# A change to a kernel

A Trainium2 kernel in Tile. Each change is traced through the code before it is run; then its result is given, and at the end why.

## The inputs

From the reference program:

~~~python
D_MODEL = 1024
BATCH = 1
SEQ = 1024
DEPTH = 1
DEC_BATCH = 1
DEC_SEQ = 32
PAST_LEN = 256
CHUNK = 64
GLA_HEADS = 4
GLA_DK = 64
GLA_DV = 128
GLA_LR = 16
GLA_GATE_TAU = 16.0
GDN_HEADS = 4
GDN_DK = 128
GDN_DV = 128
CONV_W = 4
GLA_QK = GLA_HEADS * GLA_DK
GLA_V = GLA_HEADS * GLA_DV
GDN_QK = GDN_HEADS * GDN_DK
GDN_V = GDN_HEADS * GDN_DV
GDN_QKV = 2 * GDN_QK + GDN_V
D_MIX = GLA_V + GDN_V
IN_SIZES = (GLA_QK, GLA_QK, GLA_V, GLA_LR, GLA_V, GDN_QKV, GDN_HEADS, GDN_HEADS, GDN_V)
N_IN = GLA_QK * 2 + GLA_V * 2 + GLA_LR + GDN_QKV + 2 * GDN_HEADS + GDN_V
PEER_HEADS = 8
PEER_QDIM = 256
PEER_HALF = PEER_QDIM // 2
N_KEYS = 128
N_EXPERTS = N_KEYS * N_KEYS
PEER_TOPK = 16
PEER_BLOCK = 256
NORM_EPS = 1e-6
kernel_name = "hymba_gla_gdn_peer_stream_step"
_drawn_inputs = setup_inputs
def setup_inputs(seed: int = 0) -> dict:
    key = jax.random.key(seed)
    ks = jax.random.split(key, 24)
    f32 = jnp.float32
    nrm = lambda k, shape, scale: jax.random.normal(k, shape, f32) * scale
    dt = jnp.exp(jax.random.uniform(ks[12], (DEPTH, GDN_HEADS), f32, math.log(1e-3), math.log(1e-1)))
    return {
        "x_prompt": nrm(ks[0], (BATCH, SEQ, D_MODEL), 1.0),
        "x_sample": nrm(ks[1], (DEC_BATCH, DEC_SEQ, D_MODEL), 1.0),
        "state_gla": nrm(ks[2], (DEPTH, DEC_BATCH, GLA_HEADS, GLA_DK, GLA_DV), 0.1),
        "state_gdn": nrm(ks[3], (DEPTH, DEC_BATCH, GDN_HEADS, GDN_DK, GDN_DV), 0.1),
        "state_gdn_conv": nrm(ks[4], (DEPTH, DEC_BATCH, CONV_W - 1, GDN_QKV), 1.0),
        "norm_mix_w": 1.0 + nrm(ks[5], (DEPTH, D_MODEL), 0.02),
        "w_in": nrm(ks[6], (DEPTH, D_MODEL, N_IN), D_MODEL ** -0.5),
        "gla_w_gk2": nrm(ks[7], (DEPTH, GLA_LR, GLA_QK), GLA_LR ** -0.5),
        "gla_b_gk": nrm(ks[8], (DEPTH, GLA_QK), 0.1),
        "gla_norm_w": 1.0 + nrm(ks[9], (DEPTH, GLA_DV), 0.02),
        "gdn_conv_w": nrm(ks[10], (DEPTH, CONV_W, GDN_QKV), CONV_W ** -0.5),
        "gdn_a_log": jnp.log(jax.random.uniform(ks[11], (DEPTH, GDN_HEADS), f32, 1.0, 16.0)),
        "gdn_dt_bias": jnp.log(jnp.expm1(dt)),
        "gdn_norm_w": 1.0 + nrm(ks[13], (DEPTH, GDN_DV), 0.02),
        "w_out": nrm(ks[14], (DEPTH, D_MIX, D_MODEL), D_MIX ** -0.5),
        "norm_ffn_w": 1.0 + nrm(ks[15], (DEPTH, D_MODEL), 0.02),
        "peer_wq": nrm(ks[16], (DEPTH, D_MODEL, PEER_HEADS * PEER_QDIM), D_MODEL ** -0.5),
        "peer_k1": nrm(ks[17], (DEPTH, PEER_HEADS, N_KEYS, PEER_HALF), PEER_HALF ** -0.5),
        "peer_k2": nrm(ks[18], (DEPTH, PEER_HEADS, N_KEYS, PEER_HALF), PEER_HALF ** -0.5),
        "peer_u": nrm(ks[19], (DEPTH, N_EXPERTS, D_MODEL), D_MODEL ** -0.5),
        "peer_v": nrm(ks[20], (DEPTH, N_EXPERTS, D_MODEL), D_MODEL ** -0.5),
        "norm_final_w": 1.0 + nrm(ks[21], (D_MODEL,), 0.02),
    }
def setup_inputs(seed=0):
    import zlib
    import numpy as np
    out = dict(_drawn_inputs(seed))
    spreads = {}
    factors = {'gla_norm_w': 6.87,
     'gdn_norm_w': 7.304,
     'norm_ffn_w': 8.0,
     'peer_wq': 4.343,
     'peer_k1': 4.385,
     'peer_k2': 4.439,
     'peer_u': 4.698,
     'peer_v': 4.214,
     'norm_final_w': 2.745}
    for name, (base, spread) in spreads.items():
        noise = np.random.default_rng([zlib.crc32(name.encode()), seed]).standard_normal(out[name].shape)
        drawn = base * np.exp(spread * noise) if base else spread * noise
        out[name] = __import__('jax').numpy.asarray(drawn.astype(out[name].dtype))
    for name, factor in factors.items():
        out[name] = (out[name] * factor).astype(out[name].dtype)
    return out
~~~

## The kernel

This version passes the check below. Parts that the changes do not touch are left out, as marked.

~~~python
from contextlib import ExitStack
from itertools import chain
import numpy as np
import concourse.bass as bass
import concourse.tile as tile
from concourse import mybir
from concourse._compat import with_exitstack
from concourse.masks import make_identity
F32 = mybir.dt.float32
F32R = mybir.dt.float32r
I32 = mybir.dt.int32
U32 = mybir.dt.uint32
U8 = mybir.dt.uint8
U16 = mybir.dt.uint16
BF16 = mybir.dt.bfloat16
AF = mybir.ActivationFunctionType
ALU = mybir.AluOpType
AX = mybir.AxisListType
P = 128
D = 1024
KB = D // P
SEQ = 1024
DEC = 32
NT = SEQ // P
NTOK = SEQ + DEC
TILES = list(range(NT)) + ["S"]
EPS = 1e-6
NEG = -3.0e38
TOPK = 16
NCAND = 50
LENS = [16, 8, 5, 4, 3, 2, 2, 2]
OFFS = [0, 16, 24, 29, 33, 36, 38, 40, 42, 43, 44, 45, 46, 47, 48, 49]
PROJ = [[0, 1, "S"], [2, 3, 4], [5, 6, 7]]
GROUPS = [[0], [1, "S"], [2, 3], [4, 5], [6, 7]]
DENSE = [2, 3, 4, 5, "S"]
HALVES = [9, 8]
CB = 4
BY_SLOT = [1, 6, 7]
POOLED = [0, 1, 6, 7]
OB = 2
SB = {"s_w2k_128": 9, "s_w1k_256": 4, "s_w1k_64": 6, "s_qh": 2}
COMING = {1: [0, 1], 2: [2, 3]}
CP = 2
BGN = [0, 0, 14, 14, 14, 14, 14, 14, 14]
GMN = 1
GORD = [2, 3, "S", 4, 5]
GN = 3
WB = 2
WS = 0
UB = 3
VB = 5
NG = NT + 1 - len(DENSE)
WDB = 3
EARLY = [0]
SHARED = []
SH = 4
SP0 = 2
W2 = 10
TM = 4
GT = 32
def bc(ap, shape):
    return ap.to_broadcast(shape)
@with_exitstack
def layer_kernel(ctx: ExitStack, tc: tile.TileContext, A: dict):
    nc = tc.nc
    mm = nc.tensor.matmul
    const = ctx.enter_context(tc.tile_pool(name="const", bufs=1))
    dram = ctx.enter_context(tc.tile_pool(name="dram", bufs=1, space=bass.MemoryType.DRAM))
    psum = ctx.enter_context(tc.tile_pool(name="psum", bufs=1, space=bass.MemoryType.PSUM))
    gs = ctx.enter_context(tc.tile_pool(name="gs", bufs=1, side="right"))
    rctx = ExitStack()
    rt = rctx.enter_context(tc.tile_pool(name="rt", bufs=1))
    mctx = ExitStack()
    mc = mctx.enter_context(tc.tile_pool(name="mc", bufs=1))
    mx = mctx.enter_context(tc.tile_pool(name="mx", bufs=1))
    nbank = [0]
    def bank(name, stream=None):
        if stream is None:
            nbank[0] += 1
            stream = ("rt", "gla", "rt", "gla", "gdA", "gdB")[nbank[0] % 6]
        return psum.tile([P, 512], F32, name=name, tag=stream, bufs=1 if stream in ("gdA", "gdB") else 2)
    def mixer_tables():
        tc.keep_in_program_order(nc.scalar.preload_act_table_set("natural_log_exp_and_others"))
    mixer_tables()
    ident = const.tile([P, P], F32, name="ident")
    make_identity(nc, ident)
    ones = const.tile([P, P], F32, name="ones")
    nc.gpsimd.memset(ones, 1.0)
    eps = const.tile([P, 1], F32, name="eps")
    nc.vector.memset(eps, EPS)
    tri = mc.tile([P, P], F32, name="tri")
# ... lines 92 to 94 left out
    stc = mc.tile([P, P], F32, name="stc")
# ... lines 96 to 98 left out
    iota128 = const.tile([P, P], F32, name="iota128")
    nc.gpsimd.iota(iota128, pattern=[[1, P]], base=0, channel_multiplier=0,
                   allow_small_or_imprecise_dtypes=True)
    offs = const.tile([P, 15], F32, name="offs")
    for q in range(15):
        nc.gpsimd.memset(offs[:, q:q + 1], float(OFFS[q + 1]))
    noffs = const.tile([P, 15], F32, name="noffs")
    nc.vector.tensor_scalar(noffs, offs, -1.0, 1.0, op0=ALU.mult, op1=ALU.add)
    def row_bcast(name, src, n, pool):
        t = pool.tile([P, n], F32, name=name)
        nc.sync.dma_start(t, bass.AP(tensor=src.tensor, offset=src.offset, ap=[[0, P], [1, n]]))
        return t
    def ntok(t):
        return DEC if t == "S" else P
    xres, h2d, xdram = {}, {}, {}
    MD = sum(ntok(t) for t in DENSE)
    dcol = {t: i * P for i, t in enumerate(DENSE)}
    h2Td = dram.tile([P, KB, MD], F32, name="h2Td")
    where, d_sm, d_qk, d_cv, d_tm = {}, [], [], [], []
    for g, ts in enumerate(PROJ):
        for i, t in enumerate(ts):
            where[t] = g, i
        n = i * P + ntok(t)
        d_sm.append(dram.tile([64, n], F32, name=f"d_sm{g}"))
        d_qk.append(dram.tile([P, 4, n], F32, name=f"d_qk{g}"))
        d_cv.append(dram.tile([P, 12, n], F32, name=f"d_cv{g}"))
        d_tm.append(dram.tile([3, n, 512], F32, name=f"d_tm{g}"))
    gd = dram.tile([P, P // CB, MD // GT, CB * GT], F32, name="gd")
    def rms_scale(x, n, pool):
        ss = pool.tile([P, 1], F32, name="rs_ss", bufs=3)
        if pool.name == "rt":
            junk = rt.tile([P, D], BF16, name="rs_junk", tag="T")
        elif pool.name == "dv":
            junk = dn.tile([P, D], BF16, name="rs_junk", tag="w", bufs=2)
        else:
            junk = gp.tile([P, D], F32, name="rs_junk", tag="vg", bufs=VB)
        nc.scalar.activation(junk[:n], x, AF.Square, accum_out=ss[:n])
        return inverse_rms(ss, n, pool)
    def inverse_rms(ss, n, pool):
        r = pool.tile([P, 1], F32, name="rs_r", bufs=3)
        nc.scalar.activation(r[:n], ss[:n], AF.Ln, bias=eps[:n], scale=1.0 / D)
        nc.scalar.activation(r[:n], r[:n], AF.Exp, scale=-0.5)
        return r
    def transpose_rows(dst, off, src, n, halves=(0, 1), stream=None):
        for half in halves:
            p = bank("ptr", stream)
            for j in range(4):
                b = (half * 4 + j if len(halves) == 2 else j) * P
                nc.tensor.transpose(p[:, j * P:j * P + n], src[:n, b:b + P],
                                    ident[:n, :n])
            nc.scalar.copy(dst[:, half * 4:half * 4 + 4, off:off + n],
                           p.rearrange("p (j t) -> p j t", j=4)[:, :, :n])
    def col(t):
        return SEQ if t == "S" else t * P
    def split(hi, lo, x):
        nc.scalar.copy(hi, x)
        nc.vector.tensor_tensor(lo, x, hi.bitcast(F32), op=ALU.subtract)
        return hi, lo
    def mm3(out, a, b, first, last, **kw):
        mm(out, a[0], b[0], start=first, stop=False, **kw)
        mm(out, a[1], b[0], start=False, stop=False, **kw)
        mm(out, a[0], b[1], start=False, stop=last, **kw)
    aA, egA, nrA = [], [], []
    for g, ts in enumerate(PROJ):
        aA.append(mc.tile([P, len(ts), 4], F32, name=f"aA{g}"))
        egA.append(mc.tile([P, len(ts), 12], F32, name=f"egA{g}"))
        nrA.append(mc.tile([P, len(ts), 20], F32, name=f"nrA{g}"))
    def pieces(g):
        ts = PROJ[g]
        nf = sum(t != "S" for t in ts)
        return [(0, nf, P)] + [(nf, nf + 1, DEC)] * (nf < len(ts))
    def frame_gates(g, p1, smT, dtb, nexa):
        ni = len(PROJ[g])
        a, eg = aA[g], egA[g]
        sm = p1.tile([P, ni, 8], F32, name="sm")
# ... lines 174 to 176 left out
        for i0, i1, n in pieces(g):
            for i in range(i0, i1):
                nc.tensor.transpose(p[:n, i * 64:(i + 1) * 64], smT[:64, i * P:i * P + n], ident[:64, :64])
            nc.scalar.copy(sm[:n, i0:i1, :],
                           p[:n, 64 * i0:64 * i1].rearrange("p (i c) -> p i c", c=64)[:, :, 36:44])
        S3 = [P, ni, 4]
        x = p1.tile(S3, F32, name="gx")
        nc.vector.tensor_tensor(x, sm[:, :, 0:4], bc(dtb[:, None, :], S3), op=ALU.add)
        e = p1.tile(S3, F32, name="ge")
        nc.vector.scalar_tensor_tensor(e, x, -1.0, x, op0=ALU.mult, op1=ALU.min)
        nc.scalar.activation(e, e, AF.Exp)
        ib = p1.tile(S3, F32, name="ib")
        nc.scalar.activation(ib, sm[:, :, 4:8], AF.Exp, scale=-1.0)
        nc.scalar.activation(e, e, AF.Ln, bias=ones[:, 0:1])
        nc.vector.scalar_tensor_tensor(e, x, 0.0, e, op0=ALU.max, op1=ALU.add)
# ... lines 192 to 202 left out
    def frame_norms(g, p1, ss, ib):
        ni = len(PROJ[g])
        nr = nrA[g]
        for i0, i1, n in pieces(g):
            nc.vector.tensor_scalar(ss[:n, i0:i1], ss[:n, i0:i1], EPS, None, op0=ALU.add)
        ln = p1.tile([P, ni, 8], F32, name="lnn")
        nc.scalar.activation(ln, ss, AF.Ln)
        nc.scalar.activation(nr[:, :, 0:4], ln[:, :, 0:4], AF.Exp, scale=-0.5)
        nc.scalar.activation(nr[:, :, 8:12], ln[:, :, 4:8], AF.Exp, scale=0.5)
        nc.vector.tensor_scalar(nr[:, :, 0:4], nr[:, :, 0:4], 128 ** -0.5, None, op0=ALU.mult)
        nc.vector.tensor_tensor(nr[:, :, 4:8], nr[:, :, 0:4], nr[:, :, 0:4], op=ALU.mult)
# ... lines 214 to 217 left out
    def project(g):
        tiles = PROJ[g]
        ni = len(tiles)
        N = (ni - 1) * P + ntok(tiles[-1])
        first, last = g == 0, g == len(PROJ) - 1
        sample = tiles[-1] == "S"
        streams = ("pv", "pv", "gla", "gla", "rt", "gdA", "gdB") if first else ("pv",)
        turn = [0]
        def pbank(name):
            turn[0] += 1
            return bank(name, streams[turn[0] % len(streams)])
        xin = []
        for t in tiles:
            x = rt.tile([P, D], F32, name="x", tag="xr", bufs=2)
            nc.sync.dma_start(x[:ntok(t)], A["xs"] if t == "S" else A["xp"][t * P:(t + 1) * P, :])
            xin.append(x)
            if t == tiles[0]:
                nmix = rt.tile([P, D], F32, name="nmix", tag="wqb", bufs=4)
                nc.sync.dma_start(nmix, bass.AP(tensor=A["nmix"].tensor, offset=A["nmix"].offset, ap=[[0, P], [1, D]]))
        hh = p1.tile([P, KB, 3 * P], F32R, name="hh")
        hl = p1.tile([P, KB, 3 * P], F32R, name="hl")
        def chunk(src):
            w = p1.tile(list(src.shape), F32, name="w", bufs=WS) if WS else rt.tile(list(src.shape), F32, name="w", tag="wqb", bufs=4)
            nc.sync.dma_start(w, src)
            wh = p1.tile(list(src.shape), F32R, name="wh", tag="wh", bufs=WB)
            wl = p1.tile(list(src.shape), F32R, name="wl", tag="wl", bufs=WB)
            return split(wh, wl, w)
        for i, t in enumerate(tiles):
            n, x = ntok(t), xin[i]
            ss = p1.tile([P, 1], F32, name="ss", bufs=2)
            junk = rt.tile([P, D], BF16, name="rs_junk", tag="T")
            nc.scalar.activation(junk[:n], x[:n], AF.Square, accum_out=ss[:n])
            nc.scalar.activation(ss[:n], ss[:n], AF.Ln, bias=eps[:n], scale=1.0 / D)
            nc.scalar.activation(ss[:n], ss[:n], AF.Exp, scale=-0.5)
            nc.vector.scalar_tensor_tensor(x[:n], x[:n], ss[:n], nmix[:n], op0=ALU.mult, op1=ALU.mult)
            for half in range(2):
                p = pbank("ptr")
                for j in range(4):
                    b = (half * 4 + j) * P
                    nc.tensor.transpose(p[:, j * P:j * P + n], x[:n, b:b + P], ident[:n, :n])
                ks = slice(half * 4, half * 4 + 4)
                split(hh[:, ks, i * P:i * P + n], hl[:, ks, i * P:i * P + n],
                      p.rearrange("p (j t) -> p j t", j=4)[:, :, :n])
            yield None
        def by_channel(src):
            p = pbank("pcm")
            for kh in range(2):
                w = chunk(src[kh])
                for a, b in ((w[0], hh), (w[0], hl), (w[1], hh)):
                    for k in range(4):
                        mm(p[:, :N], a[:, k], b[:, kh * 4 + k, :N], start=b is hh and a is w[0] and kh + k == 0,
                           stop=a is w[1] and kh * 4 + k == KB - 1)
            return p
        def row_tile():
            return p1.tile([P, 3 * P], F32, name="row", bufs=2)
        if first:
            cw = pk["cw"] = p1.tile([P, 12, 4], F32, name="cw")
            nc.sync.dma_start(cw, A["convw"])
            pk["gw"] = p1.tile([P, 2, P], F32, name="gw")
            for i, nm in enumerate(("glanw", "gdnnw")):
                nc.sync.dma_start(pk["gw"][:, i, :],
                                    bass.AP(tensor=A[nm].tensor, offset=A[nm].offset, ap=[[0, P], [1, P]]))
            pk["hist"] = p1.tile([P, 12, 3], F32, name="hist")
            nc.vector.memset(pk["hist"], 0.0)
            pk["tails"] = p1.tile([P, 12, 3], F32, name="tails")
            nc.sync.dma_start(pk["tails"], A["sconv"])
            pk["dtb"] = row_bcast("dtb", A["dtb"], 4, p1)
            nexa = pk["nexa"] = row_bcast("nexa", A["alog"], 4, p1)
            nc.scalar.activation(nexa, nexa, AF.Exp)
            nc.vector.tensor_scalar(nexa, nexa, -1.0, None, op0=ALU.mult)
        cw, gw, hist, tails = pk["cw"], pk["gw"], pk["hist"], pk["tails"]
        p = by_channel(A["win_s"])
        row = row_tile()
        nc.scalar.copy(row[:64, :N], p[:64, :N])
        nc.sync.dma_start(d_sm[g], row[:64, :N])
        ib = frame_gates(g, p1, row, pk["dtb"], pk["nexa"])
        yield None
        ss = p1.tile([P, ni, 8], F32, name="ssn")
        if sample:
            nc.vector.memset(ss, 1.0)
        sqs = []
        def norms():
            b, sq = sqs.pop(0)
            pn = bank("pn", "rt")
            for i, t in enumerate(tiles):
                n, o = ntok(t), i * P + (3 if t == "S" else 0)
                mm(pn[:n, i:i + 1], sq[:, o:o + n], ones[:, 0:1], start=True, stop=True)
            for i0, i1, n in pieces(g):
                nc.scalar.copy(ss[:n, i0:i1, b], pn[:n, i0:i1])
            if b == 7:
                frame_norms(g, p1, ss, ib)
        for u in range(16):
            p = by_channel(A["win_c"][u])
            if len(sqs) > (0 if u < 12 else -1) and sqs:
                norms()
            if u < 4:
                row = row_tile()
                nc.scalar.activation(row[:, :N], p[:, :N], AF.Copy, scale=0.125 if u < 2 else 1.0)
                nc.sync.dma_start(d_qk[g][:, u, :], row[:, :N])
                yield None
                continue
            b = u - 4
            nf = N - DEC if sample else N
            L = N + 3 if sample else N
            ci = p1.tile([P, 3 * P + 3], F32, name="ci", bufs=1)
            nc.vector.tensor_copy(ci[:, 0:3], hist[:, b, :])
            nc.scalar.copy(ci[:, 3:3 + nf], p[:, :nf])
            nc.vector.tensor_copy(hist[:, b, :], ci[:, nf:nf + 3])
            if sample:
                nc.vector.tensor_copy(ci[:, nf + 3:nf + 6], tails[:, b, :])
                nc.scalar.copy(ci[:, nf + 6:L + 3], p[:, nf:N])
                nc.vector.tensor_copy(tails[:, b, :], ci[:, L:L + 3])
            row = row_tile()
            nc.scalar.activation(row[:, :L], ci[:, 0:L], AF.Copy, scale=cw[:, b, 0:1])
            for i in range(1, 4):
                nc.vector.scalar_tensor_tensor(row[:, :L], ci[:, i:i + L], cw[:, b, i:i + 1], row[:, :L],
                                               op0=ALU.mult, op1=ALU.add)
            nc.scalar.activation(row[:, :L], row[:, :L], AF.Silu)
            mixer_tables()
            if b < 8:
                sq = p1.tile([P, 3 * P], F32, name="sq", bufs=1)
                nc.scalar.activation(sq[:, :L], row[:, :L], AF.Square)
                sqs.append((b, sq))
            nc.sync.dma_start(d_cv[g][:, b, 0:nf], row[:, 0:nf])
            if sample:
                nc.sync.dma_start(d_cv[g][:, b, nf:], row[:, nf + 3:L])
            yield None
        for u in range(6):
            c, hf = divmod(u, 2)
            acc = [pbank("ptm") for _ in range((ni + 1) // 2)]
            ps = [acc[i // 2][:, (i % 2) * 256:(i % 2) * 256 + 256] for i in range(ni)]
            for kh in range(4):
                w = chunk(A["win_t"][u, kh])
                for ws, hs in ((w[0], (hh, hl)), (w[1], (hh,))):
                    for i, t in enumerate(tiles):
                        n = ntok(t)
                        for k in range(2):
                            for h in hs:
                                mm(ps[i][:n], h[:, kh * 2 + k, i * P:i * P + n], ws[:, k],
                                   start=kh == 0 and k == 0 and ws is w[0] and h is hh and i % 2 == 0,
                                   stop=ws is w[1] and kh * 2 + k == KB - 1, skip_group_check=True)
                yield None
            os = []
            for i, t in enumerate(tiles):
                n = ntok(t)
                o = p1.tile([P, 256], F32, name="o", bufs=OB)
                nc.scalar.activation(o[:n], ps[i][:n], AF.Silu if c else AF.Copy)
                os.append(o)
            if c:
                mixer_tables()
# ... lines 368 to 378 left out
    def inputs(t):
        n = ntok(t)
        g, c0 = where[t][0], where[t][1] * P
        sml = mtile(t, [64, n], "sml", bufs=2)
        nc.sync.dma_start(sml, d_sm[g][:, c0:c0 + n])
        nc.vector.memset(sml[32:33], 1.0)
        qk = mtile(t, [P, 4, n], "qk", bufs=2)
        nc.sync.dma_start(qk, d_qk[g][:, :, c0:c0 + n])
        cv = mtile(t, [P, 12, n], "cv", bufs=2)
        nc.sync.dma_start(cv, d_cv[g][:, :, c0:c0 + n])
        mixT[t] = rt.tile([P, KB, n], F32, name="mixT", tag="mixS" if t == "S" else "mixT", bufs=1 if t == "S" else 3)
        return gdn_free(t, cv), gla(t, qk, sml[:33])
    def by_token(t, c):
        n = ntok(t)
        g, c0 = where[t][0], where[t][1] * P
        x = mx.tile([P, 512], F32, name=f"tm{c}", tag="tm", bufs=TM)
        nc.sync.dma_start(x[:n], d_tm[g][c, c0:c0 + n, :])
        return x
    def mtile(t, shape, name, tag=None, bufs=1):
        if t != "S":
            return mx.tile(shape, F32, name=name, tag=tag or name, bufs=bufs)
        tag = "s_" + (f"{tag}_{int(np.prod(shape[1:]))}" if tag in ("w1k", "w2k") else name)
        return sp.tile(shape, F32, name=name, tag=tag, bufs=SB.get(tag, 1))
    def out_proj(tiles):
        for t in tiles:
            xres[t] = rt.tile([P, D], F32, name="xr", bufs=2)
            nc.sync.dma_start(xres[t][:ntok(t)], A["xs"] if t == "S" else A["xp"][t * P:(t + 1) * P, :])
        for half in range(8):
            w = rt.tile([P, KB, P], F32, name="wch", tag="wqb", bufs=4)
            nc.sync.dma_start(w, A["wout"][half])
            for t in tiles:
                n = ntok(t)
                p = bank("pwo", "rt")
                for kb in range(KB):
                    mm(p[:n, :P], mixT[t][:, kb, :], w[:, kb, :], start=(kb == 0), stop=(kb == KB - 1))
                xs = xres[t][:n, half * P:(half + 1) * P]
                nc.vector.tensor_tensor(xs, xs, p[:n, :P], op=ALU.add)
            yield None
        for t in tiles:
            n = ntok(t)
            xdram[t] = dram.tile([n, D], F32, name=f"xd_{t}")
            nc.sync.dma_start(xdram[t], xres[t][:n])
    def route(tiles):
        offs = {}
        N = 0
# ... lines 424 to 426 left out
        h2T = rt.tile([P, KB, N], F32, name="h2T", bufs=1)
        nffn = rt.tile([P, D], F32, name="nffn", tag="wqb", bufs=4)
        nc.sync.dma_start(nffn, bass.AP(tensor=A["nffn"].tensor, offset=A["nffn"].offset, ap=[[0, P], [1, D]]))
        for t in tiles:
# ... lines 431 to 437 left out
            else:
                h2d[t] = dram.tile([n, D], F32, name=f"h2d_{t}")
                nc.sync.dma_start(h2d[t], h2[:n])
        vt = {t: rt.tile([P, 16, 16], F32, name="vt", bufs=2) for t in tiles}
        it = {t: rt.tile([P, 16, 16], U16, name="it", bufs=2) for t in tiles}
        for b in range(16):
            w = rt.tile([P, KB + 1, P], F32, name="wqb", tag="wqb", bufs=4)
            nc.sync.dma_start(w, A["wq"][b])
            p = bank("pq", "rt")
            for kb in range(KB):
                mm(p[:, :N], w[:, kb, :], h2T[:, kb, :], start=(kb == 0), stop=(kb == KB - 1))
            qb = rt.tile([P, N], F32, name="qb", bufs=2)
            nc.scalar.copy(qb, p[:, :N])
            ps = bank("psc", "rt")
            for i, t in enumerate(tiles):
                n = ntok(t)
                mm(ps[:n, i * P:(i + 1) * P], qb[:, offs[t]:offs[t] + n], w[:, KB, :], start=True, stop=True)
            for i, t in enumerate(tiles):
                n = ntok(t)
                sc = rt.tile([P, P], F32, name="sc", bufs=2)
                nc.scalar.copy(sc[:n], ps[:n, i * P:(i + 1) * P])
                sc2 = rt.tile([P, P], F32, name="sc2", bufs=2)
# ... lines 460 to 470 left out
    def routing(tiles):
        yield from out_proj(tiles)
        yield from route(tiles)
    def gla(t, qk, glrT):
# ... lines 475 to 477 left out
        if t == "S":
            S = mtile(t, [P, 2, P], "s1_S", tag="w1k", bufs=8)
            nc.sync.dma_start(S, A["sgla"].rearrange("(c two) d e -> (two d) c e", two=2))
        else:
            S = S1["P"]
# ... lines 483 to 494 left out
        G = mtile(t, [P, 2, n], "G", tag="w1k", bufs=8)
# ... lines 496 to 509 left out
        att = mtile(t, [P, 4, n], "att", tag="att", bufs=1)
        nc.vector.memset(att, 0.0)
        for lv in range(-1, n.bit_length() - 1):
            if lv < 0:
                qh, kh = qk[:, 0:2], qk[:, 2:4]
            else:
                s = 1 << lv
                E = mtile(t, [P, 2, n], "E", tag="w1k", bufs=8)
# ... lines 518 to 524 left out
                kh = mtile(t, [P, 2, n], "kh", tag="w1k", bufs=8)
# ... lines 526 to 551 left out
        mix = head_norm(n, oh, None, g1, sp.tile([P, 512], F32, name="s_mix") if t == "S" else None)
# ... lines 553 to 563 left out
        transpose_rows(mixT[t], 0, mix, n, halves=[0], stream=st)
    def head_norm(n, o, rq, gate, mix=None):
        which = "A" if rq is None else "B"
        if mix is None:
            mix = mx.tile([P, 512], F32, name="mix")
        ss = mx.tile([P, 4], F32, name="hn_ss" + which, bufs=1)
        junk = mx.tile([P, P], F32, name="hn_junk" + which)
# ... lines 571 to 583 left out
    def gdn_free(t, cv):
# ... lines 585 to 602 left out
        LT = mtile(t, [P, 4, n], "LT", tag="w2k", bufs=W2)
# ... lines 604 to 610 left out
        QK = mtile(t, [P, 4, n], "QK", tag="w2k", bufs=W2)
        nc.vector.tensor_tensor(QK[:n], pq[:n, :4 * n].rearrange("p (h t) -> p h t", h=4), dec[:n], op=ALU.mult)
        def v3(p):
            return p[:n, :4 * n].rearrange("p (h t) -> p h t", h=4)
        X = mtile(t, [P, 4, n], "X", tag="w2k", bufs=W2)
        XT = mtile(t, [P, 4, n], "XT", tag="w2k", bufs=W2)
        idb = bc(ident[:n, None, :n], [n, 4, n])
        nlv = n.bit_length() - 1
        for lv in range(nlv):
            if lv == 0:
                ML = mtile(t, [P, 4, n], "ML", tag="w2k", bufs=W2)
# ... lines 622 to 635 left out
            def blk(x, half):
                return x.rearrange("p (b x) -> p b x", x=2 * s)[:, :, half * s:(half + 1) * s]
            def upd(x, p, half):
                xv = x[:n].rearrange("p h (b x) -> p (h b) x", x=2 * s)[:, :, half * s:(half + 1) * s]
                nc.vector.tensor_tensor(xv, xv, p[:n, :2 * n].rearrange("p (c x) -> p c x", x=s), op=ALU.subtract)
# ... lines 641 to 654 left out
    def gdn_state(t):
        n = ntok(t)
        if t == "S":
            S = mx.tile([P, 4, P], F32, name="s2_S", tag="w2k", bufs=W2)
            nc.sync.dma_start(S, A["sgdn"].rearrange("h d e -> d h e"))
        else:
            S = S2["P"]
# ... lines 662 to 668 left out
        kt = mx.tile(H4, F32, name="kt", tag="w2k", bufs=W2)
# ... lines 670 to 674 left out
        vy = mx.tile(H4, F32, name="vy", tag="w2k", bufs=W2)
# ... lines 676 to 686 left out
        py = bank("py", "gdB")
        for h in range(4):
            mm(py[:n, h * P:(h + 1) * P], XT[:n, h, :], ry[:n, h, :], start=True, stop=True)
        z = mx.tile(H4, F32, name="z", tag="w2k", bufs=W2)
        nc.vector.tensor_tensor(z[:n], py[:n].rearrange("p (h d) -> p h d", h=4), bc(nbr2[:n, :, None], [n, 4, P]),
                                op=ALU.mult)
        zd = mx.tile(H4, F32, name="zd", tag="w2k", bufs=W2)
# ... lines 694 to 698 left out
        o = mx.tile([P, 512], F32, name="od", tag="w2k", bufs=W2)
# ... lines 700 to 719 left out
        transpose_rows(mixT[t], 0, o, n, halves=[1], stream="gdB")
    def select(t, vt, it, h0=0, h1=8):
        n, H = ntok(t), h1 - h0
        hs = slice(h0, h1)
        v4 = vt.rearrange("p (h two) k -> p h two k", two=2)[:n, hs]
        i4 = it.rearrange("p (h two) k -> p h two k", two=2)[:n, hs]
        ca = rt.tile([P, 8, NCAND], F32, name="ca")
# ... lines 727 to 731 left out
        scv = rt.tile([P, 8, 16], F32, name="scv")
        pos = rt.tile([P, 8, 16], U16, name="pos")
        yield None
        for h in range(H):
            ca2 = rt.tile([P, NCAND], F32, name="ca2", bufs=2)
# ... lines 737 to 744 left out
        posf = rt.tile([P, 8, 16], F32, name="posf")[:n, :H]
        nc.vector.tensor_copy(posf, pos[:n, :H])
        S3 = [n, H, 16]
        M = rt.tile([P, 15, P], U8, name="M")[:n, :, :H * 16]
# ... lines 749 to 752 left out
        if h0 == 0:
            pool = rt if t in DENSE else gs
            picked[t] = [rt.tile([P, P], U16, name="i1", bufs=len(DENSE)), rt.tile([P, P], U16, name="i2", bufs=len(DENSE)),
                         pool.tile([P, P], F32, name="gate", bufs=len(DENSE) if t in DENSE else NG)]
        i1, i2, g3 = [x.rearrange("p (h k) -> p h k", h=8)[:n, hs] for x in picked[t][:3]]
        nc.scalar.copy(i1, bc(i4[:, :, 0, 0:1], S3))
        base = rt.tile([P, 8, 16], F32, name="base")[:n, :H]
# ... lines 760 to 766 left out
        nc.vector.tensor_tensor(base, posf, base, op=ALU.subtract)
        q2 = rt.tile([P, 8, 16], U16, name="q2")[:n, :H]
        nc.vector.scalar_tensor_tensor(q2, posf, float(OFFS[8]), base, op0=ALU.is_lt, op1=ALU.mult)
        T = rt.tile([P, 8, 16, 8], U16, name="T")[:n, :H]
        nc.scalar.copy(T, bc(i4[:, :, 1, None, 0:8], [n, H, 16, 8]))
        for w in (8, 4, 2, 1):
            bit = rt.tile([P, 8, 16], U16, name="bit", bufs=2)[:n, :H]
# ... lines 774 to 782 left out
        gsum = rt.tile([P, 8], F32, name="gsum")[:n, :H]
# ... lines 784 to 789 left out
    def selecting(wait=False):
        while chosen or (wait and running[0]):
            if chosen:
                yield from select(*chosen.pop(0))
            else:
                yield None
    def mark_end():
        running[0] = False
        yield None
    def gate_matrix(t):
        i1, i2, gate = sel[t]
        n = ntok(t)
        ff = gx.tile([P, 2, P], F32, name="ff")
# ... lines 803 to 807 left out
        fw = gx.tile([P, 3, P], F32, name="gmf")
        nc.scalar.copy(fw[:, :, :n], p[:, :3 * n].rearrange("p (a t) -> p a t", a=3))
        f1, f2, gT = [fw[:, i, :] for i in range(3)]
        for ch in range(n // GT):
            st = gx.tile([P, P, GT], F32, name="gst", bufs=2)
            for q in range(GT // 4):
                t0 = ch * GT + q * 4
                Aq = gx.tile([P, 4, P], F32, name="gA", tag="gab", bufs=6)
                Bq = gx.tile([P, 4, P], F32, name="gB", tag="gab", bufs=6)
# ... lines 817 to 829 left out
    def dense_in():
        M = MD
        hl = dn.tile([P, KB, M], F32R, name="hl")
        hh = dn.tile([P, KB, M], F32R, name="hh")
        hp = []
        for kb in range(KB):
            hx = dn.tile([P, M], F32, name="hx", tag="w", bufs=2)
            nc.sync.dma_start(hx, h2Td[:, kb, :])
            hp.append(split(hh[:, kb, :], hl[:, kb, :], hx))
        return hp
    def dense(hp):
        M = MD
        MF = M - DEC
        DQ = D // 4
        whole = DENSE[:-1]
        acc = [dv.tile([P, D], F32, name=f"acc{t}") for t in whole]
        accS = dv.tile([P, DQ], F32, name="accS")
        pS = bank("pS", "gdB")
        vrows = A["v"].rearrange("(a b) d -> b a d", b=P)
        for j in range(P // CB):
            G = dv.tile([P, M // GT, CB, GT], F32, name="G", bufs=2)
# ... lines 851 to 853 left out
            for b in range(CB):
                blk = j * CB + b
                ux = dv.tile([P, KB, P], F32, name="ux", tag="vx", bufs=4)
                nc.sync.dma_start(ux, A["ut"][blk])
                uh = dv.tile([P, KB, P], F32R, name="uh", bufs=2)
                ul = dv.tile([P, KB, P], F32R, name="ul", bufs=2)
                u = split(uh, ul, ux)
                w = dn.tile([P, M], F32, name="w", bufs=2)
# ... lines 862 to 876 left out
                wh = dv.tile([P, MF], F32R, name="wh", bufs=CB)
                wl = dv.tile([P, MF], F32R, name="wl", bufs=CB)
                ws.append(split(wh, wl, w[:, :MF]))
                vx = dv.tile([P, D], F32, name="vx", tag="vx", bufs=4)
                nc.sync.dma_start(vx, vrows[blk])
                vh = dv.tile([P, D], F32R, name="vh", bufs=CB)
                vl = dv.tile([P, D], F32R, name="vl", bufs=CB)
# ... lines 884 to 900 left out
        nf = dv.tile([P, D], F32, name="nfD", tag="vx", bufs=4)
        load_nfin(nf)
        def whole_norm(ti):
            final_norm(acc[ti], dv, nf)
            nc.sync.dma_start(A["yp"][whole[ti] * P:(whole[ti] + 1) * P, :], acc[ti])
        def short_norm():
            sq = dn.tile([P, 2, P], F32, name="sq", tag="w", bufs=2)
            nc.vector.tensor_tensor(accS, accS, pS[:, :DQ], op=ALU.add)
            ss = dv.tile([P, 1], F32, name="rs_ss", bufs=3)
# ... lines 910 to 917 left out
            nfS = dn.tile([P, DQ], F32, name="nfS", tag="w", bufs=2)
# ... lines 919 to 928 left out
    def load_nfin(dst):
        nc.sync.dma_start(dst, bass.AP(tensor=A["nfin"].tensor, offset=A["nfin"].offset, ap=[[0, P], [1, D]]))
    def final_norm(x, pool, nf):
        r = rms_scale(x, P, pool)
        nc.vector.scalar_tensor_tensor(x, x, r, nf, op0=ALU.mult, op1=ALU.mult)
    def idx_of(ap):
        return bass.IndirectOffsetOnAxis(ap=ap, axis=0)
    def row_numbers(t, hs):
        if hs.start == 0:
            picked[t] += [rt.tile([P, P], F32, name="ef"), gs.tile([P, P], I32, name="ei", bufs=NG)]
        i1, i2, _, ef, ei = [x[:, hs.start * 16:hs.stop * 16] for x in picked[t]]
        nc.vector.scalar_tensor_tensor(ef, i1, 128.0, i2, op0=ALU.mult, op1=ALU.add)
        nc.vector.tensor_copy(ei, ef)
    def prepare_rows(t):
        _, _, gate, ef, ei = picked[t]
        if t in BY_SLOT:
            return ei, None, gate
        eiT = gs.tile([P, P], I32, name="eiT", bufs=NG - len(BY_SLOT))
        pe = bank("pe", "rt")
        nc.tensor.transpose(pe[:, :P], ef, ident)
        nc.vector.tensor_copy(eiT, pe[:, :P])
        return ei, eiT, gate
    def u_phase(t, ei, eiT, gate):
        act = gs.tile([P, P], F32, name="act", bufs=2)
        h2 = ge.tile([P, D], F32, name="h2", bufs=1)
        nc.sync.dma_start(h2, h2d[t])
        yield None
        for k in range(P):
            e = t == 0 or k % 4 < 3
            g = (ge if e else gp).tile([P, D], F32, name="ug", bufs=UB if e else 1)
# ... lines 959 to 966 left out
        with tc.high_priority():
# ... lines 968 to 972 left out
            if t not in BY_SLOT:
                wT = gs.tile([P, P], F32, name="wT", bufs=2)
# ... lines 975 to 978 left out
    def v_phase(t):
# ... lines 980 to 982 left out
        for r in range(32):
            wd = gp.tile([P, 4, 32], F32, name="wd", bufs=WDB)
# ... lines 985 to 987 left out
            for c in range(4):
                tok = c * 32 + r
                g = gp.tile([P, D], F32, name="vg", bufs=VB)
# ... lines 991 to 999 left out
        x = gp.tile([P, D], F32, name="xf", tag="vg", bufs=VB)
# ... lines 1001 to 1004 left out
        nf = gp.tile([P, D], F32, name="nf", tag="vg", bufs=VB)
# ... lines 1006 to 1008 left out
    def v_slots(t, more):
        _, _, ei, act = ready[t]
        x = gp.tile([P, D], F32, name="xf", tag="vg", bufs=VB)
        nc.sync.dma_start(x, xdram[t])
        for k in range(P):
            if more and k % 8 >= 4:
                g = ge.tile([P, D], F32, name="ug", bufs=UB) if k % 8 < 7 else gp.tile([P, D], F32, name="ug", bufs=1)
            else:
                g = gp.tile([P, D], F32, name="vg", bufs=VB)
            nc.gpsimd.indirect_dma_start(out=g, out_offset=None, in_=A["v"], in_offset=idx_of(ei[:, k:k + 1]))
            if t in SHARED and k % SH == SH - 1:
                nc.scalar.activation(g, g, AF.Copy, scale=act[:, k:k + 1])
                if k == SH - 1:
                    y = g
# ... lines 1023 to 1029 left out
        nf = gp.tile([P, D], F32, name="nf", tag="vg", bufs=VB)
        load_nfin(nf)
        final_norm(x, gp, nf)
        nc.sync.dma_start(A["yp"][t * P:(t + 1) * P, :], x)
    def urgent(gen):
        while True:
            with tc.high_priority():
                if next(gen, 0) == 0:
                    return
            yield None
    def some(gen, n, pace=1):
        while n is None or n > 0:
            for _ in range(pace):
                if next(gen, 0) == 0:
                    return
            n = n and n - 1
            yield None
    def values(t, more):
        return v_slots(t, more) if t in BY_SLOT else urgent(v_phase(t))
    def weave(*gens):
        gens = [g for g in gens if g is not None]
        while gens:
            for g in list(gens):
                if next(g, 0) == 0:
                    gens.remove(g)
    ready = {}
    p1ctx = ExitStack()
    p1 = p1ctx.enter_context(tc.tile_pool(name="p1", bufs=1))
    spctx = ExitStack()
    sp = spctx.enter_context(tc.tile_pool(name="sp", bufs=1, side="right"))
    weave(project(0))
    lmt = mc.tile([P, 7, P], BF16, name="lmt")
    lm0 = mc.tile([P, P], F32, name="lm0")
    lmw = mc.tile([P, P], F32, name="lmw", tag="eps2")
    lmu = mc.tile([P, 8, P], U8, name="lmu")
    nc.gpsimd.memset(lmt, 1.0)
    for i in range(7):
        s = 1 << i
        nb = P // (2 * s)
        lm = lm0 if i == 0 else lmw
        nc.gpsimd.memset(lm, 1.0)
        for dst, pats in ((lm, (([[-2 * s, nb], [0, 2], [0, s]], 0, 1),
                                ([[2 * s, nb], [0, 2], [0, s]], s - 1, -1),
                                ([[0, nb], [1, 2], [0, s]], -1, 0))),
                          (lmt[:, i, :], (([[-2 * s, nb], [0, 2], [0, s]], -s, 1),
                                          ([[2 * s, nb], [0, 2], [0, s]], 2 * s - 1, -1),
                                          ([[0, nb], [-1, 2], [0, s]], 0, 0)))):
            v = dst.rearrange("p (n h s) -> p n h s", n=nb, h=2)
            for pat, base, cm in pats:
                nc.gpsimd.affine_select(out=v, in_=v, pattern=pat, base=base, channel_multiplier=cm,
# ... lines 1080 to 1082 left out
    gk2 = mc.tile([33, 256], F32, name="gk2")
# ... lines 1084 to 1087 left out
    S1["P"] = mc.tile([P, 2, P], F32, name="s1_P")
    S2["P"] = mc.tile([P, 4, P], F32, name="s2_P")
    nc.gpsimd.memset(S1["P"], 0.0)
    nc.gpsimd.memset(S2["P"], 0.0)
    sel, picked, mixT = {}, {}, {}
    gdn_pending = {}
    behind, chosen = iter(()), []
    coming = {k: project(g) for g, ks in COMING.items() for k in ks[:1]}
    for g, ks in COMING.items():
        for k in ks[1:]:
            coming[k] = coming[ks[0]]
    for k in range(NT + 1):
        parts = [selecting(), some(behind, BGN[k])]
        if k in coming:
            last = coming[k] is not coming.get(k + 1)
            parts.append(some(coming[k], None if last else 13, 1 if not last else CP))
        if k:
            parts.append(gdn_state(k - 1) if k != 2 else chain(gdn_state(1), gdn_state("S")))
        if k == 0:
            free_s, gla_s = inputs("S")
        if k < NT:
            parts += inputs(k)
        if k < 2:
            parts.append((free_s, gla_s)[k])
        weave(*parts)
        if k == 2:
            spctx.close()
            ge = ctx.enter_context(tc.tile_pool(name="ge", bufs=1, side="right", reuse_waits="tile"))
        if k in coming and last and k + 1 not in coming:
            p1ctx.close()
            gp = ctx.enter_context(tc.tile_pool(name="gp", bufs=1, side="right", reuse_waits="tile"))
        for g in GROUPS:
            if k and max(t for t in g if t != "S") == k - 1:
                if g is GROUPS[0]:
                    with tc.high_priority():
                        weave(routing(g))
                        weave(selecting())
                else:
                    behind = chain(behind, routing(g))
    nc.sync.dma_start(A["o_gla_p"].rearrange("(c two) d e -> (two d) c e", two=2), S1["P"])
    nc.sync.dma_start(A["o_gdn_p"].rearrange("h d e -> d h e"), S2["P"])
    mctx.close()
    gx = rctx.enter_context(tc.tile_pool(name="gx", bufs=1, reuse_waits="tile"))
    dn = ctx.enter_context(tc.tile_pool(name="dn", bufs=1, side="right", reuse_waits="tile"))
    running = [True]
    gms = chain(*(gate_matrix(t) for t in GORD[:GN]))
    weave(selecting(True), chain(behind, mark_end()), some(gms, None, GMN))
    weave(selecting(), chain(gms, *(gate_matrix(t) for t in GORD[GN:])))
    hp = dense_in()
    rctx.close()
    dv = ctx.enter_context(tc.tile_pool(name="dv", bufs=1, reuse_waits="tile"))
    dense(hp)
    prev = None
    for t in [t for g in GROUPS for t in g if t not in DENSE]:
        weave(values(prev, False) if prev is not None else None, u_phase(t, *sel[t]))
        prev = t
    weave(values(prev, True))
OUTS = dict(yp=(SEQ, D), ys=(DEC, D), o_gla_p=(4, 64, 128), o_gdn_p=(4, 128, 128), o_conv_p=(128, 12, 3),
            o_gla_s=(4, 64, 128), o_gdn_s=(4, 128, 128), o_conv_s=(128, 12, 3))
def prepare(x_prompt, x_sample, state_gla, state_gdn, state_gdn_conv, norm_mix_w, w_in, gla_w_gk2, gla_b_gk,
# ... lines 1148 to 1151 left out
    gq, gk, gv, glr, gg, dqkv, da, db, dz = [w[:, a:b] for a, b in zip(edges[:-1], edges[1:])]
    def rows(m):
        return m.reshape(KB, P, m.shape[1]).transpose(1, 0, 2)
    wc = np.concatenate([gq, gk, dqkv, gv, gg, dz], 1)
    wsm = np.zeros((D, P), w.dtype)
    wsm[:, 0:16], wsm[:, 36:40], wsm[:, 40:44] = glr, da, db
    def parts(m, k):
        return rows(m).reshape(P, KB // k, k, m.shape[1]).transpose(1, 0, 2, 3)
    win_c = np.stack([parts(wc[:, i:i + P], 4) for i in range(0, 2048, P)])
    win_t = np.stack([parts(wc[:, i:i + 256], 2) for i in range(2048, 3584, 256)])
    wo = np.asarray(w_out)[0]
    wqm = np.asarray(peer_wq)[0]
    k1, k2 = np.asarray(peer_k1)[0], np.asarray(peer_k2)[0]
    k12 = np.stack([k1, k2], 1).reshape(16, P, P).transpose(2, 0, 1)
    return dict(
# ... lines 1167 to 1169 left out
        nmix=np.asarray(norm_mix_w), nffn=np.asarray(norm_ffn_w), nfin=np.asarray(norm_final_w)[None],
        win_c=win_c, win_t=win_t, win_s=parts(wsm, 4),
        gk2=np.asarray(gla_w_gk2)[0], bgk=np.asarray(gla_b_gk), glanw=np.asarray(gla_norm_w),
        gdnnw=np.asarray(gdn_norm_w), convw=np.asarray(gdn_conv_w)[0].reshape(4, 12, P).transpose(2, 1, 0),
        alog=np.asarray(gdn_a_log), dtb=np.asarray(gdn_dt_bias),
        wout=np.stack([rows(wo[:, i:i + P]) for i in range(0, D, P)]),
        wq=np.stack([np.concatenate([rows(wqm[:, b * P:(b + 1) * P]), k12[:, b:b + 1]], 1) for b in range(16)]),
        ut=np.asarray(peer_u)[0].reshape(P, P, KB, P).transpose(1, 3, 2, 0),
        u=np.asarray(peer_u)[0], v=np.asarray(peer_v)[0])
def kernel(**inputs):
# ... lines 1180 to 1183 left out
    for name, a in prepare(**inputs).items():
        a = np.ascontiguousarray(a)
        arrays[name] = a
        A[name] = nc.dram_tensor(name, a.shape, mybir.dt.from_np(a.dtype), kind="ExternalInput").ap()
    for name, shape in OUTS.items():
        A[name] = nc.dram_tensor(name, shape, F32, kind="ExternalOutput").ap()
# ... lines 1190 to 1192 left out
    def conv(a):
        return np.ascontiguousarray(a.transpose(2, 1, 0)).reshape(1, 1, 3, 1536)
# ... lines 1195 to 1197 left out
~~~

## The check

Each version is built for the chip and then run in the instruction-level simulator with its race detector on. The run must end, and the outputs must be finite and agree with the reference within bounds. A version can fail by a data race, a semaphore race, a deadlock, NaN or inf, wrong values, a read of memory that it has not written, or a refusal by the build. The simulator fills memory that was never written with NaN and refuses most reads of bytes that still belong to an earlier tile. Tile gives a tile its slot at its first write; tiles of one tag take their slots in the order in which the code first writes them, while other ready work may be reordered; a deadlock over slots is found when the kernel is built.

## Change 1, to the kernel above

~~~diff
--- before.py
+++ after.py
@@ -30,7 +30,7 @@
 NCAND = 50
 LENS = [16, 8, 5, 4, 3, 2, 2, 2]
 OFFS = [0, 16, 24, 29, 33, 36, 38, 40, 42, 43, 44, 45, 46, 47, 48, 49]
-PROJ = [[0, 1, "S"], [2, 3, 4], [5, 6, 7]]
+PROJ = [[0], [1, 2, "S"], [3, 4, 5], [6, 7]]
 GROUPS = [[0], [1, "S"], [2, 3], [4, 5], [6, 7]]
 DENSE = [2, 3, 4, 5, "S"]
 HALVES = [9, 8]
@@ -39,7 +39,8 @@
 POOLED = [0, 1, 6, 7]
 OB = 2
 SB = {"s_w2k_128": 9, "s_w1k_256": 4, "s_w1k_64": 6, "s_qh": 2}
-COMING = {1: [0, 1], 2: [2, 3]}
+COMING = {1: [0], 2: [1, 2], 3: [3, 4]}
+SCALL = 1
 CP = 2
 BGN = [0, 0, 14, 14, 14, 14, 14, 14, 14]
 GMN = 1
@@ -228,15 +229,21 @@
             return bank(name, streams[turn[0] % len(streams)])
         xin = []
         for t in tiles:
-            x = rt.tile([P, D], F32, name="x", tag="xr", bufs=2)
+            x = rt.tile([P, D], F32, name="x", tag="wqb", bufs=4)
             nc.sync.dma_start(x[:ntok(t)], A["xs"] if t == "S" else A["xp"][t * P:(t + 1) * P, :])
             xin.append(x)
             if t == tiles[0]:
                 nmix = rt.tile([P, D], F32, name="nmix", tag="wqb", bufs=4)
                 nc.sync.dma_start(nmix, bass.AP(tensor=A["nmix"].tensor, offset=A["nmix"].offset, ap=[[0, P], [1, D]]))
-        hh = p1.tile([P, KB, 3 * P], F32R, name="hh")
-        hl = p1.tile([P, KB, 3 * P], F32R, name="hl")
+        if first:
+            hs = [p1.tile([P, KB, P], F32, name="h", tag="hh")]
+        else:
+            hs = [p1.tile([P, KB, 3 * P], F32R, name=nm) for nm in ("hh", "hl")]
         def chunk(src):
+            if first:
+                w = p1.tile(list(src.shape), F32, name="w", tag=("wh", "wl")[turn[0] % 2], bufs=WB)
+                nc.sync.dma_start(w, src)
+                return w,
             w = p1.tile(list(src.shape), F32, name="w", bufs=WS) if WS else rt.tile(list(src.shape), F32, name="w", tag="wqb", bufs=4)
             nc.sync.dma_start(w, src)
             wh = p1.tile(list(src.shape), F32R, name="wh", tag="wh", bufs=WB)
@@ -256,17 +263,20 @@
                     b = (half * 4 + j) * P
                     nc.tensor.transpose(p[:, j * P:j * P + n], x[:n, b:b + P], ident[:n, :n])
                 ks = slice(half * 4, half * 4 + 4)
-                split(hh[:, ks, i * P:i * P + n], hl[:, ks, i * P:i * P + n],
-                      p.rearrange("p (j t) -> p j t", j=4)[:, :, :n])
+                p = p.rearrange("p (j t) -> p j t", j=4)[:, :, :n]
+                if first:
+                    nc.scalar.copy(hs[0][:, ks], p)
+                else:
+                    split(*[h[:, ks, i * P:i * P + n] for h in hs], p)
             yield None
         def by_channel(src):
             p = pbank("pcm")
             for kh in range(2):
                 w = chunk(src[kh])
-                for a, b in ((w[0], hh), (w[0], hl), (w[1], hh)):
+                for a, b in [(w[0], h) for h in hs] + [(x, hs[0]) for x in w[1:]]:
                     for k in range(4):
-                        mm(p[:, :N], a[:, k], b[:, kh * 4 + k, :N], start=b is hh and a is w[0] and kh + k == 0,
-                           stop=a is w[1] and kh * 4 + k == KB - 1)
+                        mm(p[:, :N], a[:, k], b[:, kh * 4 + k, :N], start=b is hs[0] and a is w[0] and kh + k == 0,
+                           stop=a is w[-1] and b is hs[0] and kh * 4 + k == KB - 1)
             return p
         def row_tile():
             return p1.tile([P, 3 * P], F32, name="row", bufs=2)
@@ -327,20 +337,27 @@
                 nc.vector.tensor_copy(ci[:, nf + 3:nf + 6], tails[:, b, :])
                 nc.scalar.copy(ci[:, nf + 6:L + 3], p[:, nf:N])
                 nc.vector.tensor_copy(tails[:, b, :], ci[:, L:L + 3])
-            row = row_tile()
-            nc.scalar.activation(row[:, :L], ci[:, 0:L], AF.Copy, scale=cw[:, b, 0:1])
+            nb = 3 if first else 1
+            if b % nb == 0:
+                rows = row_tile()[:, :nb * L].rearrange("p (b x) -> p b x", b=nb)
+            row = rows[:, b % nb]
+            nc.scalar.activation(row, ci[:, 0:L], AF.Copy, scale=cw[:, b, 0:1])
             for i in range(1, 4):
-                nc.vector.scalar_tensor_tensor(row[:, :L], ci[:, i:i + L], cw[:, b, i:i + 1], row[:, :L],
+                nc.vector.scalar_tensor_tensor(row, ci[:, i:i + L], cw[:, b, i:i + 1], row,
                                                op0=ALU.mult, op1=ALU.add)
-            nc.scalar.activation(row[:, :L], row[:, :L], AF.Silu)
+            if b % nb < nb - 1:
+                yield None
+                continue
+            nc.scalar.activation(rows, rows, AF.Silu)
             mixer_tables()
+            b -= nb - 1
             if b < 8:
-                sq = p1.tile([P, 3 * P], F32, name="sq", bufs=1)
-                nc.scalar.activation(sq[:, :L], row[:, :L], AF.Square)
-                sqs.append((b, sq))
-            nc.sync.dma_start(d_cv[g][:, b, 0:nf], row[:, 0:nf])
+                sq = p1.tile([P, 3 * P], F32, name="sq", bufs=1)[:, :nb * L].rearrange("p (b x) -> p b x", b=nb)
+                nc.scalar.activation(sq, rows, AF.Square)
+                sqs.extend((b + i, sq[:, i]) for i in range(min(nb, 8 - b)))
+            nc.sync.dma_start(d_cv[g][:, b:b + nb, 0:nf], rows[:, :, 0:nf])
             if sample:
-                nc.sync.dma_start(d_cv[g][:, b, nf:], row[:, nf + 3:L])
+                nc.sync.dma_start(d_cv[g][:, b:b + nb, nf:], rows[:, :, nf + 3:L])
             yield None
         for u in range(6):
             c, hf = divmod(u, 2)
@@ -348,14 +365,14 @@
             ps = [acc[i // 2][:, (i % 2) * 256:(i % 2) * 256 + 256] for i in range(ni)]
             for kh in range(4):
                 w = chunk(A["win_t"][u, kh])
-                for ws, hs in ((w[0], (hh, hl)), (w[1], (hh,))):
+                for ws, hw in [(w[0], hs)] + [(x, hs[:1]) for x in w[1:]]:
                     for i, t in enumerate(tiles):
                         n = ntok(t)
                         for k in range(2):
-                            for h in hs:
+                            for h in hw:
                                 mm(ps[i][:n], h[:, kh * 2 + k, i * P:i * P + n], ws[:, k],
-                                   start=kh == 0 and k == 0 and ws is w[0] and h is hh and i % 2 == 0,
-                                   stop=ws is w[1] and kh * 2 + k == KB - 1, skip_group_check=True)
+                                   start=kh == 0 and k == 0 and ws is w[0] and h is hs[0] and i % 2 == 0,
+                                   stop=ws is w[-1] and kh * 2 + k == KB - 1, skip_group_check=True)
                 yield None
             os = []
             for i, t in enumerate(tiles):
@@ -1102,15 +1119,13 @@
             last = coming[k] is not coming.get(k + 1)
             parts.append(some(coming[k], None if last else 13, 1 if not last else CP))
         if k:
-            parts.append(gdn_state(k - 1) if k != 2 else chain(gdn_state(1), gdn_state("S")))
-        if k == 0:
-            free_s, gla_s = inputs("S")
+            parts.append(gdn_state(k - 1) if k != SCALL + 1 else chain(gdn_state(k - 1), gdn_state("S")))
         if k < NT:
             parts += inputs(k)
-        if k < 2:
-            parts.append((free_s, gla_s)[k])
+        if k == SCALL:
+            parts += inputs("S")
         weave(*parts)
-        if k == 2:
+        if k == SCALL + 1:
             spctx.close()
             ge = ctx.enter_context(tc.tile_pool(name="ge", bufs=1, side="right", reuse_waits="tile"))
         if k in coming and last and k + 1 not in coming:
~~~

### Trace

1. Hunks in order.
- `PROJ` becomes four groups. This changes `where`, `d_sm/d_qk/d_cv/d_tm`, `aA/egA/nrA` and `pieces`.
- `COMING` gains a key and `SCALL = 1` is added. This changes when each `project(g)` runs and when p1 closes.
- `x` moves from rt tag `xr` (2) to `wqb` (4). For group 0, `hh/hl` becomes one F32 tile under tag `hh`. `chunk` returns one F32 tile in tag `wh` or `wl`.
- Transposed rows are copied, not split, for group 0. `by_channel` iterates over `hs` and `w`.
- The convolution groups three blocks in one `row` tile when `first`; `sq` and `sqs` follow.
- The `win_t` loop uses `hw`, with new start/stop tests.
- The main loop moves both S generators to k = 1 and closes sp at `SCALL + 1` = 2.

2. Is every group projected before `inputs` reads it? `weave(project(0))` drains [0]. `coming` is {0: project(1), 1 and 2: project(2), 3 and 4: project(3)}. At k=0, `last` is true, so `some(..., None, 2)` drains [1,2,"S"]. At k=1 project(2) takes 13 steps and at k=2 the rest, so tiles 3, 4, 5 are ready at k=3. project(3) ends at k=4, ahead of tile 6 at k=6. S is read at k=1 from group 1. All the DRAM writes are traced before their reads.

3. p1's life: at k=0, `k + 1 not in coming` is false, since 1 is a key; at k=2, key 3 is present. At k=4, `last` holds and 5 is absent, so p1 closes after project(3) is exhausted. ge opens at k=2 while p1 is live, as in the old k=3 layout; gp still opens only after p1 is gone. The order of closes is unchanged.

4. Do the four small mc tile sets grow? Payload per partition stays nine frames: 16+48+48+32 = 144 bytes for `aA` against 3 × 48; `egA` and `nrA` keep 9 × 48 and 9 × 80. No tile in p1 becomes larger: the group 0 `h` is 4 KiB in a 12 KiB `hh` slot, and `x` at 4 KiB fits a 4.5 KiB `wqb` slot. Space is not a concern.

5. Can `wqb` deadlock? Group 0 takes two slots (x, nmix), and its `chunk` takes none. Group 1 takes x1, nmix, x2, xS: exactly four. The next `wqb` writer is its own `chunk`, reached after the three tile segments, so each x is released by its transposes and nmix by the last multiply. Nothing else uses `wqb` at k=0, since `behind` is empty. Group 2 at k=1 again takes four (x3, nmix, x4, x5); pace 1 processes tile 3 in the first round, 4 in the next and 5 in the third. `routing([0])` is woven only after k=1's weave, past those segments. At k=3 `routing([1,"S"])` takes one `wch` and finishes with it in its step; project(3) takes x6, nmix, x7 and handles tile 6 in that round and tile 7 in the next. No tile's release hangs on a later `wqb` tile.

6. Group 0 weights: `w` is F32 under tag `("wh","wl")[turn[0] % 2]`, two slots each. In `by_channel`, `pbank` advances turn once and both kh chunks use one tag's two slots. In `win_t`, ni=1, one `pbank` per u, four chunks rotate in two slots; each is consumed in its own segment. Shapes [P,4,128] and [P,2,256] are both 2 KiB. `return w,` gives a tuple, so `w[1:]` is empty.

7. Start and stop. Group 0: pairs = [(w0, h)]; start at kh=k=0, stop at kh=1, k=3, where `w[-1]` is `w[0]`. Both operands are F32, N = 128. Other groups: (wh,hh),(wh,hl),(wl,hh), as before; stop on wl with k=7. In `win_t`, `h is hs[0] and i % 2 == 0` sets start once per bank. For ni=3, i=1 shares a bank with i=0 without start: the Trainium skill's PSUM page says a cleared bit makes a flagless matmul overwrite, and the columns 256 up are disjoint. For ni=2 one bank suffices; for ni=1 only half is used. Is `hs` rebound by the loop, as the old text did? No: it is `hw` now.

8. Convolution, group 0: N = L = nf = 128, 3 × 128 = 384 columns fit `row`. u=4: b=0 makes `rows`, writes `rows[:, 0]`, yields; u=5 writes 1; u=6 writes 2, then Silu over all three, every byte written. `hist` is stored with the unmodified b before `b -= nb - 1`. At b=2 it becomes 0; the store covers d_cv blocks 0..2 with [P,3,128] on both sides. Last trip b=11 becomes 9, covering 9..11. No other `row_tile` call lies between parts of one triple.

9. Is the one-slot `sq` overwritten while entries are pending? u=6 queues 0,1,2; norms pops at u=7, 8, 9. At u=9 the pop precedes the new `sq` for 3,4,5, popped at u=10, 11, 12. At u=12, `min(3, 8 - 6)` = 2 queues 6 and 7, popped at 13 and 14. b==7 reaches `frame_norms` at u=14, so every ss column is filled.

10. Group 1: N = 288, L = 291, nf = 256, nb = 1. `rows` is [P,1,291]. S squares start at 2·128+3 = 259 and end at 291. The store `rows[:, :, 259:291]` has 32 columns, equal to `d_cv[1][:, b:b+1, 256:]`. `tails` is loaded in group 0 under `pk` and first used here. The conv state outputs sit in left-out lines 368 to 378; which flag guards them cannot be read.

11. `frame_gates` with ni=1: `pieces` gives (0,1,128); group 1 gives (0,2,128),(2,3,32), the old group 0 form. The fill of the unused S rows of `sm` lies in left-out lines 174 to 176. `ssn` is memset where `sample` holds.

12. S at k=1: `gdn_free("S")` now runs beside `gdn_state(0)`, `gdn_free(1)`, both gla generators. Its `w2k` tiles sit in sp with nine slots, apart from mx's ten, while gla S uses `s_w1k_*`. gla S was at k=1 already, and the S state step remains at k=2, after `gdn_state(1)`, before sp closes. The possible contention is a one-buffer bank, `gdA` or `gdB`; the bank calls in `gdn_free` are left out. Tile's slot waits order sharing, and the printed lines show no cycle. `mixT["S"]` is set before `routing([1,"S"])`, queued at the end of k=2.

13. Weighing: no printed line yields an unwritten read, a wrong index or a stuck slot. The riskiest new access is the three-block `rows`/`sq` reuse, closed by the pop order at u=9 and u=12. The residue is in unseen lines: the guard of the conv state store and the banks of `gdn_free`. The forecast is that the version passes.

Verdict before the run: it passes the check (chance of passing: 79 in 100).

### Result

The version passed the check.

## Why change 1 passed

A near version deadlocked:

~~~text
DeadlockException: Deadlock detected!
Tile x_6438 (needed by I-6439, InstDMACopy from kernel.py::233) is waiting for a slot of tag 'xr' of pool 'rt' (bufs=2); all of that tag's slots are held by xr_6412, xr_6414.
Tile base_10513 (needed by I-10514, InstMemset from kernel.py::777) is waiting for a slot of tag 'base' (without tag= or offset=, a tile's tag is its name) of pool 'rt' (bufs=1); all of that tag's slots are held by base_9885.
Tile ci_7343 (needed by I-7344, InstTensorCopy from kernel.py::333) is waiting for a slot of tag 'ci' (without tag= or offset=, a tile's tag is its name) of pool 'p1' (bufs=1); all of that tag's slots are held by ci_7160.
[cut]
~~~

From that version to this one:

~~~diff
--- before.py
+++ after.py
@@ -230,5 +230,5 @@
         xin = []
         for t in tiles:
-            x = rt.tile([P, D], F32, name="x", tag="xr", bufs=2)
+            x = rt.tile([P, D], F32, name="x", tag="wqb", bufs=4)
             nc.sync.dma_start(x[:ntok(t)], A["xs"] if t == "S" else A["xp"][t * P:(t + 1) * P, :])
             xin.append(x)
~~~

The easiest break was project(3) starting at k=3 in the same weave as `routing([1,"S"])`, whose `out_proj` first claims both `xr` slots (`bufs=2`) for the residual rows of 1 and S. They are kept at least until the eight `wch` passes have added into them and they are stored.

In the near version `x` shares that tag. The message shows it: x_6438 waits for `xr`, held by xr_6412 and xr_6414. Likely chain: without `x`, project(3)'s transposes and matmuls stall; its `nmix` and the `w` tiles of `chunk` keep `wqb` slots, later `wch` tiles wait behind them, and `xr` is never freed. The message prints only the first link of this loop; the `base` and `ci` waits show other work stalled too.

Here `tag="wqb", bufs=4` keeps projection loads off `xr`. At k=3 one `wch`, x6, `nmix` and x7 make four, and none needs `xr`.

The old kernel kept `x` in `xr` safely: project(2) began at k=2, and `routing([1,"S"])` was queued only after that weave.

The deciding rule, a tag's slots pass on only on release, in order of first write, comes from the check's statement and the message.

On a chip. No chip run of this version is shown, and a pass in the simulator leaves that open.

The trace in hindsight. The forecast was right. Step 5 decided it: it counted `wqb` through project(3) at k=3 beside `routing([1,"S"])`. It never said why leaving `xr` matters, so the hazard avoided went unnamed. A false step: step 1 says "moves both S generators to k = 1"; the old `(free_s, gla_s)[k]` already ran `gla_s` at k=1, so only `free_s` moved, as step 12 says. The counts in steps 4 and 6 to 10 recompute. Steps 10 and 11 left conv-state and `sm` code unseen, and step 12 the banks of `gdn_free`; the pass settles these doubts for this simulated run only.

To carry over. When a generator is started earlier or later so that it overlaps another phase, list the tags both write and check whether one phase holds all slots of a shared tag while its release needs work queued behind the other.
